# A change to a kernel

A Trainium2 kernel in raw Bass. Each change is traced through the code before it is run; then its result is given, and at the end why.

## The inputs

From the reference program:

~~~python
D_MODEL = 1024
BATCH = 1
SEQ = 256
DEPTH = 2
N_MEM = 256
DN_HEADS = 4
DN_DK = 128
DN_DV = 128
DN_CONV = 4
DN_CHUNK = 64
SWA_HEADS = 8
SWA_KV_HEADS = 2
SWA_DH = 64
WINDOW = 128
XA_HEADS = 4
XA_DH = 128
D_FF = 2816
N_BRANCH = 3
BRANCH_W = 512
DEEPNORM_ALPHA = (2 * DEPTH) ** 0.25
DEEPNORM_BETA = (8 * DEPTH) ** -0.25
LN_EPS = 1e-5
RMS_EPS = 1e-6
NEG_INF = -1e30
IN_SPLITS = (DN_HEADS * DN_DK, DN_HEADS * DN_DK, DN_HEADS * DN_DV, DN_HEADS, DN_HEADS,
             DN_HEADS * DN_DV, SWA_HEADS * SWA_DH, SWA_KV_HEADS * SWA_DH, SWA_KV_HEADS * SWA_DH,
             XA_HEADS * XA_DH, N_BRANCH * D_MODEL)
D_IN = sum(IN_SPLITS)
VALUE_SEGMENTS = (2, 8)
GROUP_WIDTH = D_MODEL // 4
N_GROUPS = 5
MIX_WIDTH = N_GROUPS * GROUP_WIDTH
POOL_WINDOWS = (2, 4, 8, 16)
POOL_CH = GROUP_WIDTH // len(POOL_WINDOWS)
CONV_WIDTH = 31
SHORT_CONV_WIDTH = 3
DIFF_HEADS = 4
DIFF_HEAD_DIM = GROUP_WIDTH // (2 * DIFF_HEADS)
MEM_HEADS = 4
Q_BLOCK = 128
PEER_HEADS = 8
def setup_inputs(seed=0):
    out = dict(first_inputs(seed))
    for name, value in second_inputs(seed + 1).items():
        if name != "x":
            out[name + "_2"] = value
    return out
def setup_inputs(seed=0):
    import zlib
    import numpy as np
    out = dict(_drawn_inputs(seed))
    spreads = {}
    factors = {'mem': 4.434,
     'mem_ln_g': 8.0,
     'mem_ln_b': 8.0,
     'dn_a_log': 2.8,
     'dn_norm_w': 8.0,
     'swa_sinks': 8.0,
     'w_mem_kv': 3.291,
     'conv_ln_g_2': 5.393,
     'conv_ln_b_2': 5.619,
     'diff_qk_norm_2': 5.92,
     'diff_subln_2': 6.026,
     'mem_norm_2': 4.252,
     'mem_qk_norm_2': 4.002,
     'group_norm_2': 2.775,
     'norm_ffn_2': 7.8}
    for name, (base, spread) in spreads.items():
        noise = np.random.default_rng([zlib.crc32(name.encode()), seed]).standard_normal(out[name].shape)
        drawn = base * np.exp(spread * noise) if base else spread * noise
        out[name] = __import__('jax').numpy.asarray(drawn.astype(out[name].dtype))
    for name, factor in factors.items():
        out[name] = (out[name] * factor).astype(out[name].dtype)
    return out
~~~

## The kernel

This version passes the check below. Parts that the changes do not touch are left out, as marked.

~~~python
import math
from contextlib import ExitStack
import numpy as np
import concourse.bass as bass
from concourse import mybir
F32 = mybir.dt.float32
U32 = mybir.dt.uint32
ALU = mybir.AluOpType
ACT = mybir.ActivationFunctionType
AX = mybir.AxisListType
P = 128
D = 1024
KC = D // P
T = 256
TT = T // P
DEPTH = 2
F = 2816
FC = F // P
HEADS = 4
CHUNK = 64
SW_HEADS = 8
SW_DH = 64
ALPHA = (2 * DEPTH) ** 0.25
# ... lines 24 to 26 left out
BLOCKS = 16
SLAB = BLOCKS * P
RING = 3
BANKS = 3
GU_SLABS = FC
DOWN_SLABS = KC * FC // BLOCKS
# ... lines 33 to 38 left out
OUT_SLABS = 4
FFN1_AT = 0
MEM_AT = FFN1_AT + GU_SLABS + DOWN_SLABS
WIN_AT = MEM_AT + MEM_SLABS
BR_AT = WIN_AT + WIN_SLABS
OUT_AT = BR_AT + BR_SLABS
FFN2_AT = OUT_AT + OUT_SLABS
MEM_STATS_AT, GB_AT = 4, 12
SLABS = FFN2_AT + GU_SLABS + DOWN_SLABS
# ... lines 48 to 53 stand in the diff
CONST_AT = {name: P * i for i, name in enumerate(CONSTS)}
CHUNK_COL = P * len(CONSTS)
CONST_COLS = CHUNK_COL + 2
LN_G, LN_B = 0, 3 * KC
# ... lines 58 to 63 left out
PRM_COLS = SINKS + SW_HEADS
class Signal:
    def __init__(self, sem, per_layer, before=0):
        self.sem, self.per_layer, self.before = sem, per_layer, before
    def at(self, layer, n):
        return layer * self.per_layer + (self.before + n)
class Steps:
    def __init__(self, eng, sem):
        self.eng, self.sem, self.n = eng, sem, 0
    def did(self, instruction):
        instruction.then_inc(self.sem, 1)
        self.n += 1
    def join(self):
        self.eng.wait_ge(self.sem, self.n)
def signals_of(nc, stack, prefix=""):
    def sem(name):
        return stack.enter_context(nc.semaphore(prefix + name))
    def sig(name, per_layer, before=0):
        return Signal(sem(name), per_layer, before)
    def in_turn(name, *counts):
        one, at, all_ = sem(name), 0, sum(counts)
# ... lines 85 to 90 left out
def first_block(nc, stack, bank, x_tok, x_in, x_rows, stream, wba, params, mem_rows, mem_ln, ln_rows, consts):
    sem, sig, in_turn = signals_of(nc, stack)
    with ExitStack() as ctx:
        def sb(name, *shape):
            return ctx.enter_context(nc.sbuf_tensor(name, [P, *shape], F32))
        stat = bank[7]
        x = sb("x", KC, T)
        ring = sb("ring", RING, BLOCKS, P)
        hid = sb("hid", 24 * T)
        arena = sb("arena", 24 * T)
# ... lines 101 to 103 left out
        prm_all = sb("prm", DEPTH, PRM_COLS)
        wba_all = sb("wba_sb", DEPTH, KC * 2 * HEADS)
        memln = sb("memln", 2 * KC)
# ... lines 107 to 110 left out
        mem_n = sb("mem_n", KC, T)
        hidden = hid[:, 0:FC * T].rearrange("p (j t) -> p j t", t=T)
# ... lines 113 to 120 left out
        kT = sb("kT", HEADS, T)
        qT = sb("qT", HEADS, T)
        z = sb("z", HEADS, T)
        xaq = sb("xaq", HEADS, T)
        swq = sb("swq", HEADS, T)
# ... lines 126 to 132 left out
        dec = sb("dec", TT, HEADS, P)
        at_ = sb("at_", TT, HEADS, P)
        lt = sb("lt", TT, HEADS, P)
        X = sb("X", TT, HEADS, P)
        Y = sb("Y", TT, HEADS, P)
        Q = sb("Q", TT, HEADS, P)
        qkT = sb("qkT", TT, HEADS, P)
        kbe = sb("kbe", TT, HEADS, P)
        gb = ktail[:, :, :, :, :].rearrange("p a j h c -> p (a j h c)").rearrange("p (r d) -> p r d", d=D)
        vb = sb("vb", TT, HEADS, P)
        qdec = sb("qdec", TT, HEADS, P)
        o_dn = kT
        o_xa = sb("o_xa", HEADS, T)
        silu_sb = o_sw
        sm = sb("sm", 8, 16)
        vT = Q[:, :, :, :].rearrange("p a h c -> p (a h c)").rearrange("p (h t) -> p h t", t=T)
        gU = X
        bdiag = Y
        u_sb = dec
        wT = X
        v_new = Q[:, 0]
# ... lines 154 to 159 stand in the diff
        mem_loaded = sem("mem_loaded")
        gb_loaded = sig("gb_loaded", 48)
        slab_loaded = [sig(f"slab_loaded{k}", 16 * (SLABS // RING)) for k in range(RING)]
# ... lines 163 to 169 stand in the diff
        z_dve = sig("z_dve", 6, 2)
        z_act = sig("z_act", 6)
        zT_done = sig("zT_done", 6, 2)
        x_dve = sig("x_dve", 6, 2)
        x_act = sig("x_act", 6, 2)
        x_tok_ready = sig("x_tok_ready", 6)
# ... lines 176 to 217 left out
        def sync(sp, during_last):
# ... lines 219 to 223 left out
            sp.dma_start(x[:, :, :], x_in).then_inc(x_loaded, 16)
            for n in range(RING):
                fetch(n)
            sp.dma_start(y, mem_rows).then_inc(mem_loaded, 16)
            sp.dma_start(memln[:, :], mem_ln).then_inc(mem_loaded, 16)
            sp.dma_start(cst[:, :], consts).then_inc(in_loaded, 16)
            sp.dma_start(prm_all[:, :, :], params).then_inc(in_loaded, 16)
            sp.dma_start(wba_all[:, :, :], wba).then_inc(in_loaded, 16)
            sp.dma_start(x_tok[:, :, :], x_rows).then_inc(in_loaded, 16)
            for n in range(RING, DEPTH * SLABS):
                fetch(n)
                early = n - ((DEPTH - 1) * SLABS + FFN2_AT + 6)
                if 0 <= early < EARLY_LOADS:
                    if early == 0:
                        sp.wait_ge(slab_done.sem, slab_done.at(DEPTH - 1, FFN2_AT))
                    during_last(sp, early)
        def tensor(pe, during_last):
            mm = nc.tensor.matmul
            def slab(l, s):
                pe.wait_ge(slab_loaded[s % RING].sem, slab_loaded[s % RING].at(l, 16 * (s // RING + 1)))
                return ring[:, s % RING]
# ... lines 245 to 250 left out
            def x_waits(l, n, tt):
                pe.wait_ge(x_dve.sem, x_dve.at(l, 2 * n + tt + 1))
# ... lines 253 to 259 stand in the diff
                for c in range(KC):
                    last = nc.tensor.transpose(bank[b + c // 4][:, (c % 4) * P:(c % 4) * P + P],
                                               src[:, tt, c * P:c * P + P], c_("ident"))
                last.then_inc(zT_done.sem, 1)
            def by_rows(l, n, lhs, chunks, at, ready):
                slabs = chunks // 2
                def part(w, r, tt, half):
                    k = 2 * w + r
                    return mm(bank[3 + 2 * tt + half][:, :], lhs[:, k, tt * P:tt * P + P],
                              rows(w)[:, r * D + half * HALF:r * D + half * HALF + HALF],
                              start=(k == 0), stop=(k == chunks - 1))
# ... lines 271 to 280 left out
                tail = range(slabs - LAST, slabs)
                for w in tail:
                    slab(l, at + w)
                    for half in range(2):
# ... lines 285 to 287 left out
                        if w == tail[-1]:
                            last.then_inc(acc_done.sem, 1)
# ... lines 290 to 293 left out
                for w in tail[1:]:
                    for r in range(2):
                        last = part(w, r, 1, 0)
                last.then_inc(acc_done.sem, 1)
                if l < DEPTH - 1 or n < 2:
                    to_channels(l, n, 0, y)
                for w in tail[1:]:
# ... lines 301 to 311 stand in the diff
                        n = 2 * f - 1
                        for tt in range(TT):
                            if tt == 1:
                                to_channels(l, n, 1, y)
                            x_waits(l, n, tt)
                            for half in range(2):
                                for k in range(KC):
# ... lines 319 to 344 stand in the diff
                    for kk in range(4):
                        k = 4 * s + kk
                        for mt in range(TT):
                            last = mm(bank[2 if mt == 0 else 0][:, :], mem_n[:, k, mt * P:mt * P + P],
# ... lines 349 to 351 left out
                x_waits(l, 0, 1)
                pe.wait_ge(in_loaded, IN_ALL)
# ... lines 354 to 359 left out
                def project(w):
                    weights = slab(l, WIN_AT + w)
# ... lines 362 to 366 left out
                    if w != 12:
                        two_tiles(out, weights, x).then_inc(slab_done.sem, 1)
# ... lines 369 to 424 left out
                def gate_half(i):
# ... lines 426 to 430 left out
                    weights = ring[:, (WIN_AT + w) % RING]
# ... lines 432 to 630 left out
                for r in range(3 * KC):
# ... lines 632 to 634 left out
                    if r % 2 == 0 and use >= BANKS:
                        pe.wait_ge(mg_read.sem, mg_read.at(l, 2 * (use - BANKS) + 2))
                    for k in range(4):
                        last = mm(bank[use % BANKS][:, (r % 2) * T:(r % 2) * T + T], w4[:, 4 * (r % 4) + k, :],
                                  branch[r % 3][:, k, :], start=(k == 0), stop=(k == 3))
                    if r % 4 == 3:
                        last.then_inc(slab_done.sem, 1)
# ... lines 642 to 648 stand in the diff
                step.did(fn(eps[:, 2:3], eps[:, 0:1], ACT.Sqrt))
                step.join()
            def root(l, n, tt):
                act.wait_ge(ln_var.sem, ln_var.at(l, 2 * n + tt + 1))
                fn(sd[:, tt, 0:1], mv[:, tt, 1:2], ACT.Sqrt, bias=eps[:, 0:1]).then_inc(ln_std.sem, 1)
            def scaled(l, n, tt):
                root(l, n, tt)
# ... lines 656 to 665 stand in the diff
                act.wait_ge(in_loaded, IN_ALL)
# ... lines 667 to 685 stand in the diff
                root_table()
# ... lines 687 to 702 stand in the diff
                act.wait_ge(ba_done.sem, ba_done.at(l, 1))
                ba = stat[:, 0:4 * HEADS].rearrange("p (t n) -> p t n", t=TT)
# ... lines 705 to 718 left out
                def silu_tile(t):
                    act.wait_ge(conv_done.sem, conv_done.at(l, t + 1))
                    fn((kT, qT, vT)[t // 4][:, t % 4, :], conv[:, t % 2, :], ACT.Silu).then_inc(silu_done.sem, 1)
# ... lines 722 to 844 left out
                for h in range(SW_HEADS):
                    for qt in range(TT):
                        a, b = (0, P) if qt == 0 else (P, 3 * P)
                        n = SW_HEADS * qt + h
                        part = prob[:, h * 3 * P + a:h * 3 * P + b]
# ... lines 850 to 875 left out
                gate_sigmoid(7)
# ... lines 877 to 888 stand in the diff
                part = slice(half * HALF, half * HALF + HALF)
                step.join()
                v_stats = v.bn_stats(parts_bn[:, tt, half, :], y[:, tt, part])
                step.did(v_stats)
            def sums(l, n, tt):
                step.join()
                v.bn_aggr(mv[:, tt, :], parts_bn[:, tt, :, :]).then_inc(ln_var.sem, 1)
            def residual(l, n, tt, half, end):
                if l == 0 and n == 0:
                    dve.wait_ge(in_loaded, IN_ALL)
# ... lines 899 to 905 stand in the diff
                step.did(v.scalar_tensor_tensor(y[:, tt, part], x_tok[:, tt, part], ALPHA, bank[3 + 2 * tt + half][:, :],
                                                ALU.mult, ALU.add))
                half_sums(tt, half)
            def over_root(l, n, tt):
                dve.wait_ge(ln_std.sem, ln_std.at(l, 2 * n + tt + 1))
                step.did(v.reciprocal(sd[:, tt, 1:2], sd[:, tt, 0:1]))
                step.join()
            def scaled(l, n, tt, width):
                v.tensor_scalar(y[:, tt, 0:width], y[:, tt, 0:width], mv[:, tt, 0:1], sd[:, tt, 1:2], ALU.subtract,
                                ALU.mult).then_inc(z_dve.sem, 1)
            def scale_tile(l, n, tt):
                sums(l, n, tt)
                over_root(l, n, tt)
# ... lines 919 to 931 stand in the diff
                residual(l, n, 0, 0, end)
                residual(l, n, 0, 1, end)
                scale_tile(l, n, 0)
                if l == DEPTH - 1 and n == 2:
# ... lines 936 to 946 stand in the diff
                dve.wait_ge(gb_loaded.sem, gb_loaded.at(DEPTH - 1, 48))
                dve.wait_ge(z_dve.sem, z_dve.at(DEPTH - 1, 4 + tt + 1))
                row = x_tok[:, tt, 0:HALF]
                step.did(v.tensor_tensor(row, y[:, tt, 0:HALF], gb[:, 0, 0:HALF], ALU.mult))
                step.join()
                v.tensor_tensor(row, row, gb[:, 1, 0:HALF], ALU.add).then_inc(rows_by_dve, 1)
            def ffn(l, f, at):
                for j in range(GU_SLABS):
# ... lines 955 to 974 stand in the diff
            step.did(v.memset(vz[:, :, :, :], 0.0))
            step.did(v.memset(eps[:, 0:1], LN_EPS))
            step.did(v.memset(eps[:, 1:2], RMS_EPS))
            step.join()
# ... lines 979 to 986 stand in the diff
                                prm[:, DT_BIAS:DT_BIAS + HEADS].unsqueeze(1).broadcast_to([P, TT, HEADS]),
                                ALU.add).then_inc(a_shifted.sem, 1)
                dve.wait_ge(a_exp.sem, a_exp.at(l, 1))
                v.tensor_scalar(tiny[:, 3, :], tiny[:, 2, :], 1.0, None, ALU.add).then_inc(a_plus1.sem, 1)
# ... lines 991 to 1024 left out
                for t in range(3 * HEADS):
# ... lines 1026 to 1029 left out
                    src, acc = pad[:, w % 3, t % 2, :], conv[:, t % 2, :]
# ... lines 1031 to 1191 left out
                s3 = prob[:, 0:SW_HEADS * 3 * P].rearrange("p (h k) -> p h k", k=3 * P)
# ... lines 1193 to 1221 left out
                for r in range(3 * KC):
# ... lines 1223 to 1226 left out
                    dst = merged[:, j, :] if n == 0 else conv[:, j % 2, :]
                    v.tensor_tensor(dst, gates[:, r, :], half, ALU.mult).then_inc(mg_read.sem, 1)
                    if n > 0:
                        dve.wait_ge(mg_read.sem, mg_read.at(l, r + 1))
                        last = v.tensor_tensor(merged[:, j, :], merged[:, j, :], conv[:, j % 2, :], ALU.add)
                        if n == 1:
                            step.did(last)
                            step.join()
# ... lines 1235 to 1243 stand in the diff
                for n in range(3):
                    pool.wait_ge(gb_loaded.sem, gb_loaded.at(l, 16 * (n + 1)))
                    for tt in range(TT):
# ... lines 1247 to 1249 left out
                        part = slice(HALF if final else 0, D)
# ... lines 1251 to 1253 left out
                        g.tensor_tensor(row, row, gb[:, 1, part], ALU.add).then_inc(rows_by_pool if final else x_tok_ready.sem, 1)
# ... lines 1255 to 1270 left out
OUT_ORDER = (G_POOL, G_DIFF, G_MEM, G_SHORT, G_CONV)
# ... lines 1272 to 1321 left out
def second_block(nc, stack, bank, x_tok, stream, params, mem_rows, consts, keys, ffn_rows, peer_uv, out, rows_by_dve, rows_by_pool,
                 first_ident):
    sem, sig, in_turn = signals_of(nc, stack, "b_")
    with ExitStack() as ctx:
        def sb(name, *shape, dt=F32):
            return ctx.enter_context(nc.sbuf_tensor(name, [P, *shape], dt))
        stat = bank[7]
        edged = GT * (POOL_EDGE + T + POOL_EDGE)
        arena = sb("arena2", 68 * T + 3 * edged)
# ... lines 1331 to 1354 left out
        ring = sb("ring2", RING2, BLOCKS, P)
# ... lines 1356 to 1398 left out
        mem_loaded = sem("mem_loaded")
        in_loaded = sem("in_loaded")
# ... lines 1401 to 1407 left out
        slab_loaded = [sem(f"slab_loaded{k}") for k in range(RING2)]
        slab_done = sig("slab_done", SLABS2, RING2)
# ... lines 1410 to 1510 left out
            def slab(l, s):
                n = l * SLABS2 + s
                pe.wait_ge(slab_loaded[n % RING2], 16 * (n // RING2 + 1))
                return ring[:, n % RING2]
            def to_channels(l, n, tt):
                b = t_banks(l, n, tt)
                if n == 0:
                    pe.wait_ge(xz_dve.sem, xz_dve.at(l, tt + 1))
                    pe.wait_ge(xz_act.sem, xz_act.at(l, tt + 1))
                else:
                    pe.wait_ge(tok_ready.sem, tok_ready.at(l, tt + 1))
                for c in range(KC):
                    last = tr(bank[b[c // 4]][:, (c % 4) * P:(c % 4) * P + P], tok[:, tt, c * P:c * P + P], c_("ident"))
                last.then_inc(t_done.sem, 1)
# ... lines 1525 to 1690 left out
                def part(s, r, tt, half):
                    w = ring[:, (l * SLABS2 + S_OUT + s) % RING2].rearrange("p b n -> p (b n)")
                    return mm(bank[OUT_BANK[tt][half]][:, :], cat[:, 2 * OUT_ORDER[s] + r, tt * P:tt * P + P],
                              w[:, r * D + half * HALF:r * D + half * HALF + HALF],
                              start=(s == 0 and r == 0), stop=(s == N_GROUPS - 1 and r == 1))
# ... lines 1696 to 1852 left out
            def root_table():
                step.did(fn(eps[:, 2:3], eps[:, 0:1], ACT.Sqrt))
                step.join()
            def over_root(l, tt):
                act.wait_ge(r_ready.sem, r_ready.at(l, tt + 1))
                fn(tok[:, tt, HALF:D], x_tok[:, tt, HALF:D], ACT.Copy, scale=ss[:, tt, 2:3]).then_inc(xz_act.sem, 1)
            def by_channel(l, n, tt):
                act.wait_ge(t_done.sem, t_done.at(l, 2 * n + tt + 1))
                b = t_banks(l, n, tt)[1]
                if n == 0:
                    for c in range(4, KC):
                        last = fn(xn[:, c, tt * P:tt * P + P], bank[b][:, (c - 4) * P:(c - 4) * P + P], ACT.Copy,
                                  scale=prm[:, M_NORM + c:M_NORM + c + 1])
                else:
                    last = fn(xn[:, 4:8, tt * P:tt * P + P], bank[b][:, :].rearrange("p (c t) -> p c t", c=4), ACT.Copy)
                last.then_inc(xn_act.sem, 1)
# ... lines 1869 to 2058 left out
            def over_root(l, n, tt):
                dve.wait_ge(rms_std.sem, rms_std.at(l, 2 * n + tt + 1))
                v.reciprocal(ss[:, tt, 2:3], ss[:, tt, 1:2]).then_inc(r_ready.sem, 1)
                dve.wait_ge(r_ready.sem, r_ready.at(l, 2 * n + tt + 1))
                if n == 0:
                    v.tensor_scalar(tok[:, tt, 0:HALF], x_tok[:, tt, 0:HALF], ss[:, tt, 2:3], None, ALU.mult).then_inc(xz_dve.sem, 1)
                else:
                    stt(tok[:, tt, :], x_tok[:, tt, :], ss[:, tt, 2:3], gffn, ALU.mult, ALU.mult).then_inc(tok_ready.sem, 1)
# ... lines 2067 to 2302 left out
                def product(n):
                    tt, k, slot = n // TOPK % TT, n % TOPK, n % SLOTS
                    loaded = row_loaded[slot]
                    dve.wait_ge(loaded.sem, loaded.at(l, 16 * (n // SLOTS + 1)))
                    u = row_slot(n)[:, 0:D]
                    v.tensor_tensor_reduce(u, u, tok[:, tt, :], 1.0, 0.0, ALU.mult, ALU.add,
                                           dots[:, tt, k:k + 1]).then_inc(u_used.sem, 1)
# ... lines 2310 to 2400 left out
        for at, name in ((FFN1_AT, "ffn1"), (FFN2_AT, "ffn2")):
# ... lines 2402 to 2461 left out
        at = {S_POOL: 0, S_CONV: 256, S_GATE: 512, S_DQ: 768, S_DK: 1024, S_H: 1536, S_BG: 1792, S_CG: 2048, S_UM: 2304}
# ... lines 2463 to 2476 left out
        for at, name in ((M_NORM, "norm_mix_2"), (M_MEM, "mem_norm_2"), (M_PSCALE, "pool_scale_2"),
                         (M_CG, "conv_ln_g_2"), (M_CB, "conv_ln_b_2"), (M_GROUP, "group_norm_2")):
            cols = by_partition(a[name][l])
            o[:, at:at + cols.shape[1]] = cols
        for at, name, taps in ((M_DW, "conv_dw_2", TAPS), (M_SW, "sconv_w_2", S_TAPS)):
            o[:, at:at + GT * taps] = np.asarray(a[name][l]).reshape(taps, GT, P).transpose(2, 1, 0).reshape(P, GT * taps)
        for at, g in ((M_DQ, a["diff_qk_norm_2"][l][0]), (M_DK, a["diff_qk_norm_2"][l][1]), (M_SUB, a["diff_subln_2"][l]),
                      (M_MQ, a["mem_qk_norm_2"][l][0]), (M_MK, a["mem_qk_norm_2"][l][1])):
# ... lines 2485 to 2503 left out
        half = [np.minimum(t + w // 2, T) - np.maximum(t - w // 2, 0) for w in (2 << (2 * i), 4 << (2 * i))]
# ... lines 2505 to 2518 left out
        bank = [ctx.enter_context(nc.psum_tensor(f"bank{i}", [P, 512], F32)) for i in range(8)]
        x_tok = ctx.enter_context(nc.sbuf_tensor("x_tok", [P, TT, D], F32))
# ... lines 2521 to 2526 left out
        act_step, dve_step, pool_step = (ctx.enter_context(nc.semaphore(n)) for n in ("act_step", "dve_step", "pool_step"))
# ... lines 2528 to 2562 left out
~~~

## The check

Each version is built for the chip and then run in the instruction-level simulator with its race detector on. The run must end, and the outputs must be finite and agree with the reference within bounds. A version can fail by a data race, a semaphore race, a deadlock, NaN or inf, wrong values, a read of memory that it has not written, or a refusal by the build. The simulator fills memory that was never written with NaN and refuses most reads of bytes that still belong to an earlier tile.

## Change 1, to the kernel above

~~~diff
--- before.py
+++ after.py
@@ -48,6 +48,13 @@
 assert SLABS % RING == 0
 LAST = 3
 HALF = 512
+W_SLABS = GU_SLABS + DOWN_SLABS
+W_X, W_Y = (0, 1, 7), (6, 5, 2)
+W_ACC = {1: 0, 2: 1, 6: 3, 3: 4, 5: 6, 7: 5, 4: 2}
+LN_BANK = 3
+ACC_AT = (0, 6, 9)
+def seven_products(l, f):
+    return l < DEPTH - 1 or f == 0
 LEVELS = (1, 2, 4, 8, 16, 32)
 CONSTS = ["ident", "ones", "mean_dv", "cum", "same_chunk", "chunk0", "chunk1", "decay_bias"]
 CONSTS += [f"level{b}" for b in LEVELS] + ["sw_first", "sw_prev", "sw_own"]
@@ -154,6 +161,23 @@
         states = (Q[:, 1], sb("state_odd", HEADS, P))
         def c_(name, n=P):
             return cst[:, CONST_AT[name]:CONST_AT[name] + n]
+        def by_tile(t):
+            return t[:, :, :, :].rearrange("p a h c -> p (a h c)")
+        def by_head(t):
+            return t[:, :, :].rearrange("p h t -> p (h t)")
+        t_space = ((by_tile(dec), by_tile(at_)), (by_tile(lt), by_tile(X)), (by_head(z), by_head(o_xa)))
+        x_space = (by_tile(Y), by_tile(Q))
+        h_space = (by_tile(qkT), by_tile(kbe), by_tile(vb), by_tile(qdec), by_head(xaq), by_head(swq))
+        r_space = (by_head(kT), by_head(qT))
+        p1_sum, u2_sum, u3_sum = (arena[:, n * T:n * T + HALF] for n in (16, 18, 20))
+        def weight_sum(i, q):
+            return t_space[i % 3][(q - 1) // 2][:, (q - 1) % 2 * HALF:(q - 1) % 2 * HALF + HALF]
+        def x_sum(q):
+            return x_space[(q - 1) // 2][:, (q - 1) % 2 * HALF:(q - 1) % 2 * HALF + HALF].rearrange("p (k t) -> p k t", t=P)
+        def hidden_sums(pair, q):
+            return h_space[pair // 2].rearrange("p (a q t) -> p a q t", a=2, q=4)[:, :, q - 1, :]
+        def outputs_of(j):
+            return r_space[j % 2].rearrange("p (b t) -> p b t", t=P)
         in_loaded = sem("in_loaded")
         IN_ALL = 64
         x_loaded = sem("x_loaded")
@@ -163,7 +187,12 @@
         slab_done = sig("slab_done", SLABS, RING)
         silu_ready = sig("silu_ready", 2 * FC)
         hid_ready = sig("hid_ready", 2 * FC, BANKS)
-        acc_done = sig("acc_done", 9)
+        p1_copied = sig("p1_copied", 2 * (FC + 1))
+        gu_summed = sig("gu_summed", 2 * FC)
+        t_ready = sig("t_ready", 2 * W_SLABS)
+        xs_ready = sig("xs_ready", 8)
+        hs_ready = sig("hs_ready", 12)
+        acc_done = sig("acc_done", 15)
         ln_var = sig("ln_var", 6, 2)
         ln_std = sig("ln_std", 6, 2)
         ln_shift = sig("ln_shift", 6)
@@ -253,7 +282,7 @@
                 pe.wait_ge(x_act.sem, x_act.at(l, 2 * n + tt + 1))
             def to_channels(l, n, tt, src):
                 of_memory = l == 0 and n < 0
-                b = (3 if of_memory else 1) + 2 * tt
+                b = LN_BANK
                 pe.wait_ge(z_dve.sem, z_dve.at(l, 2 * n + tt + 1))
                 if not of_memory:
                     pe.wait_ge(z_act.sem, z_act.at(l, 2 * n + tt + 1))
@@ -301,11 +330,119 @@
                     for r in range(2):
                         last = part(w, r, 1, 1)
                     last.then_inc(slab_done.sem, 1)
+            def ffn_by_seven(l, f, at):
+                n, first = 2 * f - 1, l == 0 and f == 0
+                def free(j):
+                    if j >= BANKS:
+                        pe.wait_ge(gu_summed.sem, gu_summed.at(l, f * FC + j - BANKS + 1))
+                def first_tile(j):
+                    w, out = slab(l, at + j), bank[W_X[j % BANKS]]
+                    free(j)
+                    for at_k, lo in ((0, 0), (KC // 2, P)):
+                        for k in range(KC // 2):
+                            mm(out[:, lo:lo + P], w[:, at_k + k, :], x[:, at_k + k, 0:P], start=(k == 0), stop=(k == KC // 2 - 1))
+                def both_tiles(j):
+                    w, out_x, out_y = ring[:, (at + j) % RING], bank[W_X[j % BANKS]], bank[W_Y[j % BANKS]]
+                    free(j)
+                    pe.wait_ge(t_ready.sem, t_ready.at(l, f * W_SLABS + j + 1))
+                    def t_of(q):
+                        return weight_sum(j, q).rearrange("p (k n) -> p k n", n=P)
+                    def product(out, weights, rhs):
+                        for k in range(KC // 2):
+                            last = mm(out, weights[:, k, :], rhs[:, k, :], start=(k == 0), stop=(k == KC // 2 - 1))
+                        return last
+                    def sum_ready(m):
+                        if j == 0:
+                            pe.wait_ge(xs_ready.sem, xs_ready.at(l, 4 * f + m))
+                    product(out_y[:, 3 * P:4 * P], t_of(4), x[:, KC // 2:KC, P:T])
+                    sum_ready(1)
+                    product(out_y[:, P:2 * P], t_of(3), x_sum(3))
+                    sum_ready(2)
+                    product(out_y[:, 0:P], t_of(1), x_sum(1))
+                    sum_ready(3)
+                    product(out_x[:, 2 * P:3 * P], t_of(2), x_sum(2))
+                    sum_ready(4)
+                    product(out_y[:, 2 * P:3 * P], w[:, 3 * KC // 2:2 * KC, :], x_sum(4)).then_inc(slab_done.sem, 1)
+                if not first:
+                    x_waits(l, n, 0)
+                first_tile(0)
+                first_tile(1)
+                if not first:
+                    to_channels(l, n, 1, y)
+                first_tile(2)
+                if not first:
+                    x_waits(l, n, 1)
+                for j in range(GU_SLABS):
+                    if j >= BANKS:
+                        first_tile(j)
+                    both_tiles(j)
+                    if first and j == GU_SLABS // 2:
+                        pe.wait_ge(in_loaded, IN_ALL)
+                        to_channels(0, -1, 0, y)
+                    if first and j == GU_SLABS // 2 + 1:
+                        x_waits(0, -1, 0)
+                        to_channels(0, -1, 1, y)
+                if first:
+                    x_waits(0, -1, 1)
+                def product(w, i):
+                    pair = ring[:, (at + GU_SLABS + w) % RING].rearrange("p b n -> p (b n)")
+                    lo, hi = hidden[:, 2 * w, :], hidden[:, 2 * w + 1, :]
+                    if i == 1:
+                        lhs, rhs = lo[:, 0:P], pair[:, 0:HALF]
+                    elif i == 2:
+                        lhs, rhs = hi[:, 0:P], pair[:, D:D + HALF]
+                    elif i == 3:
+                        lhs, rhs = hidden_sums(w, 4)[:, w % 2, :], pair[:, D + HALF:2 * D]
+                    elif i == 4:
+                        lhs, rhs = hi[:, P:T], weight_sum(GU_SLABS + w, 4)
+                    else:
+                        q = {5: 1, 6: 2, 7: 3}[i]
+                        lhs, rhs = hidden_sums(w, q)[:, w % 2, :], weight_sum(GU_SLABS + w, q)
+                    return mm(bank[W_ACC[i]][:, :], lhs, rhs, start=(w == 0), stop=(w == DOWN_SLABS - 1))
+                def down_ready(w):
+                    slab(l, at + GU_SLABS + w)
+                    pe.wait_ge(hs_ready.sem, hs_ready.at(l, 6 * f + w // 2 + 1))
+                    pe.wait_ge(t_ready.sem, t_ready.at(l, f * W_SLABS + GU_SLABS + w + 1))
+                pe.wait_ge(gu_summed.sem, gu_summed.at(l, f * FC + GU_SLABS - 1))
+                for w in range(DOWN_SLABS - LAST):
+                    down_ready(w)
+                    product(w, 6)
+                    product(w, 3)
+                    product(w, 2)
+                    product(w, 7)
+                    product(w, 4)
+                    if w == 0:
+                        pe.wait_ge(gu_summed.sem, gu_summed.at(l, f * FC + GU_SLABS))
+                    product(w, 1)
+                    product(w, 5).then_inc(slab_done.sem, 1)
+                tail = range(DOWN_SLABS - LAST, DOWN_SLABS)
+                for w in tail:
+                    down_ready(w)
+                    last = product(w, 1)
+                last.then_inc(acc_done.sem, 1)
+                for w in tail:
+                    last = product(w, 6)
+                last.then_inc(acc_done.sem, 1)
+                for w in tail:
+                    last = product(w, 2)
+                last.then_inc(acc_done.sem, 1)
+                for w in tail:
+                    last = product(w, 5)
+                last.then_inc(acc_done.sem, 1)
+                for w in tail:
+                    last = product(w, 3)
+                last.then_inc(acc_done.sem, 1)
+                for w in tail:
+                    last = product(w, 7)
+                    if w == tail[-1]:
+                        last.then_inc(acc_done.sem, 1)
+                    product(w, 4).then_inc(slab_done.sem, 1)
+                to_channels(l, 2 * f, 0, y)
             def ffn(l, f, at):
                 for j in range(GU_SLABS):
                     w = slab(l, at + j)
                     out = bank[j % BANKS]
-                    if j > 0 or (l == 0 and f == 0):
+                    if j > 0:
                         pe.wait_ge(hid_ready.sem, hid_ready.at(l, f * FC + j - BANKS + 1))
                         two_tiles(out, w, x).then_inc(slab_done.sem, 1)
                     else:
@@ -319,26 +456,19 @@
                                     last = mm(out[:, half * T + tt * P:half * T + tt * P + P], w[:, half * KC + k, :],
                                               x[:, k, tt * P:tt * P + P], start=(k == 0), stop=(k == KC - 1))
                         last.then_inc(slab_done.sem, 1)
-                    if l == 0 and f == 0 and j == GU_SLABS // 2:
-                        pe.wait_ge(in_loaded, IN_ALL)
-                        to_channels(0, -1, 0, y)
-                        to_channels(0, -1, 1, y)
-                    if l == DEPTH - 1 and f == 1:
-                        during_last(pe, j)
+                    during_last(pe, j)
                 def ready(k):
                     pe.wait_ge(hid_ready.sem, hid_ready.at(l, f * FC + k + 1))
-                if l == 0 and f == 0:
-                    x_waits(0, -1, 1)
                 by_rows(l, 2 * f, hidden, FC, at + GU_SLABS, ready)
             pe.wait_ge(x_loaded, 16)
             for l in range(DEPTH):
-                ffn(l, 0, FFN1_AT)
+                ffn_by_seven(l, 0, FFN1_AT)
                 for s in range(2):
                     w = slab(l, MEM_AT + s)
                     two_tiles(bank[s], w, mem_n).then_inc(slab_done.sem, 1)
                     if s == 0:
+                        x_waits(l, 0, 0)
                         to_channels(l, 0, 1, y)
-                        x_waits(l, 0, 0)
                 pe.wait_ge(mem_evac.sem, mem_evac.at(l, 1))
                 for s in range(2):
                     w = slab(l, MEM_AT + 2 + s)
@@ -642,7 +772,10 @@
                 def merged_ready(k):
                     pe.wait_ge(mg_ready.sem, mg_ready.at(l, k + 1))
                 by_rows(l, 1, merged, KC, OUT_AT, merged_ready)
-                ffn(l, 1, FFN2_AT)
+                if seven_products(l, 1):
+                    ffn_by_seven(l, 1, FFN2_AT)
+                else:
+                    ffn(l, 1, FFN2_AT)
         def scalar(act, step, during_last):
             fn = nc.scalar.activation
             def root_table():
@@ -656,10 +789,10 @@
                 act.wait_ge(ln_shift.sem, ln_shift.at(l, 2 * n + tt + 1))
                 fn(y[:, tt, HALF:D], y[:, tt, HALF:D], ACT.Identity, bias=sd[:, tt, 2:3],
                    scale=sd[:, tt, 1:2]).then_inc(z_act.sem, 1)
-            def by_channel(l, n, tt, b, dst, gain, shift):
+            def by_channel(l, n, tt, dst, gain, shift):
                 act.wait_ge(zT_done.sem, zT_done.at(l, 2 * n + tt + 1))
                 for c in range(KC // 2, KC):
-                    last = fn(dst[:, c, tt * P:tt * P + P], bank[b + 1][:, (c % 4) * P:(c % 4) * P + P], ACT.Identity,
+                    last = fn(dst[:, c, tt * P:tt * P + P], bank[LN_BANK + 1][:, (c % 4) * P:(c % 4) * P + P], ACT.Identity,
                               bias=shift[:, c:c + 1], scale=gain[:, c:c + 1])
                 last.then_inc(x_act.sem, 1)
             def norm_params(l, n):
@@ -667,19 +800,30 @@
                 return (prm_all[:, l, LN_G + n * KC:LN_G + n * KC + KC], prm_all[:, l, LN_B + n * KC:LN_B + n * KC + KC])
             def rows_of_gain(l, n):
                 act.dma_start(gb, ln_rows[3 * l + n]).then_inc(gb_loaded.sem, 16)
+            def ffn_by_seven(l, f, at):
+                for j in range(GU_SLABS):
+                    act.wait_ge(slab_done.sem, slab_done.at(l, at + j + 1))
+                    fn(outputs_of(j)[:, 7, :], bank[W_X[j % BANKS]][:, 0:P], ACT.Copy).then_inc(p1_copied.sem, 1)
+                    act.wait_ge(gu_summed.sem, gu_summed.at(l, f * FC + j + 1))
+                    fn(silu_sb[:, j % BANKS, :].rearrange("p (a t) -> p a t", a=TT), outputs_of(j)[:, 0:4:2, :],
+                       ACT.Silu).then_inc(silu_ready.sem, 1)
+                    if l == 0 and f == 0 and j == MEM_STATS_AT:
+                        for tt in range(TT):
+                            root(0, -1, tt)
+                    if l == 0 and f == 0 and 0 <= j - GU_SLABS // 2 < TT:
+                        act.wait_ge(mem_loaded, 32)
+                        by_channel(0, -1, j - GU_SLABS // 2, mem_n, memln[:, 0:KC], memln[:, KC:2 * KC])
+                    if j == GB_AT:
+                        act.wait_ge(x_tok_ready.sem, x_tok_ready.at(l, 4 * f))
+                        rows_of_gain(l, 2 * f)
+                act.wait_ge(acc_done.sem, acc_done.at(l, ACC_AT[2 * f] + 1))
+                fn(p1_sum, bank[W_ACC[1]][:, :], ACT.Copy).then_inc(p1_copied.sem, 1)
+                root_table()
             def ffn(l, f, at):
                 for j in range(GU_SLABS):
                     act.wait_ge(slab_done.sem, slab_done.at(l, at + j + 1))
                     fn(silu_sb[:, j % BANKS, :], bank[j % BANKS][:, 0:T], ACT.Silu).then_inc(silu_ready.sem, 1)
-                    if l == 0 and f == 0 and j == MEM_STATS_AT:
-                        for tt in range(TT):
-                            root(0, -1, tt)
-                    if l == 0 and f == 0 and j == GU_SLABS // 2:
-                        act.wait_ge(mem_loaded, 32)
-                        for tt in range(TT):
-                            by_channel(0, -1, tt, 3 + 2 * tt, mem_n, memln[:, 0:KC], memln[:, KC:2 * KC])
-                    if l == DEPTH - 1 and f == 1:
-                        during_last(act, j)
+                    during_last(act, j)
                     if j == GB_AT:
                         act.wait_ge(x_tok_ready.sem, x_tok_ready.at(l, 4 * f))
                         rows_of_gain(l, 2 * f)
@@ -687,16 +831,16 @@
             act.wait_ge(zeroed, 1)
             for l in range(DEPTH):
                 prm = prm_all[:, l]
-                ffn(l, 0, FFN1_AT)
+                ffn_by_seven(l, 0, FFN1_AT)
                 scaled(l, 0, 0)
-                by_channel(l, 0, 0, 1, x, *norm_params(l, 0))
+                by_channel(l, 0, 0, x, *norm_params(l, 0))
                 scaled(l, 0, 1)
                 for s in range(2):
                     act.wait_ge(slab_done.sem, slab_done.at(l, MEM_AT + s + 1))
                     fn(kmem[:, 2 * s:2 * s + 2, :].rearrange("p h t -> p (h t)"), bank[s][:, :],
                        ACT.Copy).then_inc(mem_evac.sem, 1)
                     if s == 0:
-                        by_channel(l, 0, 1, 3, x, *norm_params(l, 0))
+                        by_channel(l, 0, 1, x, *norm_params(l, 0))
                 act.wait_ge(slab_done.sem, slab_done.at(l, MEM_AT + 4))
                 for mt in range(TT):
                     fn(vmem[:, mt, :], bank[2 if mt == 0 else 0][:, :], ACT.Copy).then_inc(mem_evac.sem, 1)
@@ -877,12 +1021,15 @@
                 root_table()
                 for tt in range(TT):
                     scaled(l, 1, tt)
-                    by_channel(l, 1, tt, 1 + 2 * tt, x, *norm_params(l, 1))
-                ffn(l, 1, FFN2_AT)
+                    by_channel(l, 1, tt, x, *norm_params(l, 1))
+                if seven_products(l, 1):
+                    ffn_by_seven(l, 1, FFN2_AT)
+                else:
+                    ffn(l, 1, FFN2_AT)
                 for tt in range(TT):
                     scaled(l, 2, tt)
                     if l < DEPTH - 1:
-                        by_channel(l, 2, tt, 1 + 2 * tt, x, *norm_params(l, 2))
+                        by_channel(l, 2, tt, x, *norm_params(l, 2))
         def vector(dve, step, during_last):
             v = nc.vector
             def half_sums(tt, half):
@@ -899,7 +1046,7 @@
                 else:
                     dve.wait_ge(x_tok_ready.sem, x_tok_ready.at(l, 2 * n + tt - 1))
                 if tt + half < 2:
-                    dve.wait_ge(acc_done.sem, acc_done.at(l, 3 * n + 2 * tt + half + 1))
+                    dve.wait_ge(acc_done.sem, acc_done.at(l, ACC_AT[n] + 2 * tt + half + 1))
                 else:
                     dve.wait_ge(slab_done.sem, slab_done.at(l, end))
                 part = slice(half * HALF, half * HALF + HALF)
@@ -919,13 +1066,132 @@
                 v.scalar_tensor_tensor(sd[:, tt, 2:3], mv[:, tt, 0:1], -1.0, sd[:, tt, 1:2], ALU.mult,
                                        ALU.mult).then_inc(ln_shift.sem, 1)
                 scaled(l, n, tt, HALF)
-            def by_channel(l, n, tt, b, dst, gain, shift):
+            def by_channel(l, n, tt, dst, gain, shift):
                 dve.wait_ge(zT_done.sem, zT_done.at(l, 2 * n + tt + 1))
                 for c in range(KC // 2):
-                    last = v.tensor_scalar(dst[:, c, tt * P:tt * P + P], bank[b][:, c * P:c * P + P], gain[:, c:c + 1],
+                    last = v.tensor_scalar(dst[:, c, tt * P:tt * P + P], bank[LN_BANK][:, c * P:c * P + P], gain[:, c:c + 1],
                                            shift[:, c:c + 1], ALU.mult, ALU.add)
                 last.then_inc(x_dve.sem, 1)
-            def norm(l, n, end):
+            def weight_sums(l, f, at, i):
+                slab = at + i
+                loaded = slab_loaded[slab % RING]
+                dve.wait_ge(loaded.sem, loaded.at(l, 16 * (slab // RING + 1)))
+                if i >= 3:
+                    dve.wait_ge(slab_done.sem, slab_done.at(l, slab - 2))
+                w = ring[:, slab % RING].rearrange("p b n -> p (b n)")
+                b11, b_1, b_2, b22 = (w[:, n * HALF:n * HALF + HALF] for n in range(4))
+                b12, b21 = (b_2, b_1) if i < GU_SLABS else (b_1, b_2)
+                t1, t2, t3, t4 = (weight_sum(i, q) for q in range(1, 5))
+                step.did(v.tensor_tensor(t1, b12, b11, ALU.subtract))
+                step.did(v.tensor_tensor(t3, b22, b12, ALU.subtract))
+                dve.wait_ge(step.sem, step.n - 1)
+                step.did(v.tensor_tensor(t2, b22, t1, ALU.subtract))
+                step.join()
+                v.tensor_tensor(t4, b21, t2, ALU.subtract).then_inc(t_ready.sem, 1)
+            def x_sums(l, f):
+                n = 2 * f - 1
+                if l == 0 and f == 0:
+                    dve.wait_ge(x_loaded, 16)
+                else:
+                    for tt in range(TT):
+                        dve.wait_ge(x_dve.sem, x_dve.at(l, 2 * n + tt + 1))
+                        dve.wait_ge(x_act.sem, x_act.at(l, 2 * n + tt + 1))
+                a11, a12 = x[:, 0:KC // 2, 0:P], x[:, KC // 2:KC, 0:P]
+                a21, a22 = x[:, 0:KC // 2, P:T], x[:, KC // 2:KC, P:T]
+                v.tensor_tensor(x_sum(3), a11, a21, ALU.subtract).then_inc(xs_ready.sem, 1)
+                v.tensor_tensor(x_sum(1), a21, a22, ALU.add).then_inc(xs_ready.sem, 1)
+                dve.wait_ge(xs_ready.sem, xs_ready.at(l, 4 * f + 2))
+                v.tensor_tensor(x_sum(2), x_sum(1), a11, ALU.subtract).then_inc(xs_ready.sem, 1)
+                dve.wait_ge(xs_ready.sem, xs_ready.at(l, 4 * f + 3))
+                v.tensor_tensor(x_sum(4), a12, x_sum(2), ALU.subtract).then_inc(xs_ready.sem, 1)
+            def pair_sums(l, f, g):
+                end = min(4 * g + 4, FC)
+                pairs = (end - 4 * g) // 2
+                dve.wait_ge(hid_ready.sem, hid_ready.at(l, f * FC + end))
+                a11, a12 = hidden[:, 4 * g:end:2, 0:P], hidden[:, 4 * g + 1:end:2, 0:P]
+                a21, a22 = hidden[:, 4 * g:end:2, P:T], hidden[:, 4 * g + 1:end:2, P:T]
+                s1, s2, s3, s4 = (hidden_sums(2 * g, q)[:, 0:pairs, :] for q in range(1, 5))
+                step.did(v.tensor_tensor(s1, a21, a22, ALU.add))
+                step.did(v.tensor_tensor(s3, a11, a21, ALU.subtract))
+                dve.wait_ge(step.sem, step.n - 1)
+                step.did(v.tensor_tensor(s2, s1, a11, ALU.subtract))
+                step.join()
+                v.tensor_tensor(s4, a12, s2, ALU.subtract).then_inc(hs_ready.sem, 1)
+            def ffn_by_seven(l, f, at):
+                if l == 0 and f == 0:
+                    weight_sums(l, f, at, 0)
+                x_sums(l, f)
+                weight_sums(l, f, at, 1)
+                for j in range(GU_SLABS):
+                    r, out_x, out_y = outputs_of(j), bank[W_X[j % BANKS]], bank[W_Y[j % BANKS]]
+                    def pairs(b):
+                        return b.rearrange("p (a t) -> p a t", a=2)
+                    dve.wait_ge(p1_copied.sem, p1_copied.at(l, f * (FC + 1) + j + 1))
+                    step.did(v.tensor_tensor(r[:, 0:8:4, :], r[:, 7, :].unsqueeze(1).broadcast_to([P, 2, P]),
+                                             pairs(out_x[:, P:3 * P]), ALU.add))
+                    step.join()
+                    step.did(v.tensor_tensor(r[:, 5:7, :], r[:, 4, :].unsqueeze(1).broadcast_to([P, 2, P]),
+                                             pairs(out_y[:, 0:2 * P]), ALU.add))
+                    step.join()
+                    step.did(v.tensor_tensor(r[:, 3, :], r[:, 6, :], out_y[:, 0:P], ALU.add))
+                    v.tensor_tensor(r[:, 1:3, :], r[:, 5:7, :], pairs(out_y[:, 2 * P:4 * P]), ALU.add).then_inc(gu_summed.sem, 1)
+                    weight_sums(l, f, at, j + 2)
+                    dve.wait_ge(silu_ready.sem, silu_ready.at(l, f * FC + j + 1))
+                    v.scalar_tensor_tensor(pairs(hidden[:, j, :]), pairs(silu_sb[:, j % BANKS, :]), 0.5, r[:, 1:4:2, :], ALU.mult,
+                                           ALU.mult).then_inc(hid_ready.sem, 1)
+                    if j % 4 == 3 or j == GU_SLABS - 1:
+                        pair_sums(l, f, j // 4)
+                    if l == 0 and f == 0:
+                        memory_norm(j)
+                for i in range(GU_SLABS + 2, W_SLABS):
+                    weight_sums(l, f, at, i)
+            def norm_by_seven(l, n, end, before_last=None):
+                dve.wait_ge(in_loaded, IN_ALL)
+                gain = prm_all[:, l, LN_G + n * KC:LN_G + n * KC + KC]
+                shift = prm_all[:, l, LN_B + n * KC:LN_B + n * KC + KC]
+                if not (l == 0 and n == 0):
+                    dve.wait_ge(x_tok_ready.sem, x_tok_ready.at(l, 2 * n))
+                def part(of, tt, half):
+                    return of[:, tt, half * HALF:half * HALF + HALF]
+                def done(m):
+                    dve.wait_ge(acc_done.sem, acc_done.at(l, ACC_AT[n] + m))
+                def from_x(tt, half, add):
+                    step.did(v.scalar_tensor_tensor(part(y, tt, half), part(x_tok, tt, half), ALPHA, add, ALU.mult, ALU.add))
+                def plus(tt, half, add):
+                    step.join()
+                    step.did(v.tensor_tensor(part(y, tt, half), part(y, tt, half), add, ALU.add))
+                def acc(i):
+                    return bank[W_ACC[i]][:, :]
+                dve.wait_ge(p1_copied.sem, p1_copied.at(l, (n // 2 + 1) * (FC + 1)))
+                from_x(0, 0, p1_sum)
+                done(2)
+                step.did(v.tensor_tensor(u2_sum, p1_sum, acc(6), ALU.add))
+                step.join()
+                from_x(0, 1, u2_sum)
+                done(3)
+                plus(0, 0, acc(2))
+                half_sums(0, 0)
+                done(4)
+                plus(0, 1, acc(5))
+                done(5)
+                plus(0, 1, acc(3))
+                half_sums(0, 1)
+                scale_tile(l, n, 0)
+                from_x(1, 1, acc(5))
+                done(6)
+                step.did(v.tensor_tensor(u3_sum, u2_sum, acc(7), ALU.add))
+                plus(1, 1, u3_sum)
+                half_sums(1, 1)
+                by_channel(l, n, 0, x, gain, shift)
+                dve.wait_ge(slab_done.sem, slab_done.at(l, end))
+                from_x(1, 0, acc(4))
+                plus(1, 0, u3_sum)
+                half_sums(1, 0)
+                scale_tile(l, n, 1)
+                if before_last is not None:
+                    before_last()
+                by_channel(l, n, 1, x, gain, shift)
+            def norm(l, n, end, before_last=None):
                 dve.wait_ge(in_loaded, IN_ALL)
                 gain = prm_all[:, l, LN_G + n * KC:LN_G + n * KC + KC]
                 shift = prm_all[:, l, LN_B + n * KC:LN_B + n * KC + KC]
@@ -936,11 +1202,13 @@
                     last_rows(0)
                 residual(l, n, 1, 0, end)
                 if l < DEPTH - 1 or n < 2:
-                    by_channel(l, n, 0, 1, x, gain, shift)
+                    by_channel(l, n, 0, x, gain, shift)
                 residual(l, n, 1, 1, end)
                 scale_tile(l, n, 1)
+                if before_last is not None:
+                    before_last()
                 if l < DEPTH - 1 or n < 2:
-                    by_channel(l, n, 1, 3, x, gain, shift)
+                    by_channel(l, n, 1, x, gain, shift)
                 else:
                     last_rows(1)
             def last_rows(tt):
@@ -955,20 +1223,19 @@
                     dve.wait_ge(silu_ready.sem, silu_ready.at(l, f * FC + j + 1))
                     v.scalar_tensor_tensor(hidden[:, j, :], silu_sb[:, j % BANKS, :], 0.5, bank[j % BANKS][:, T:2 * T], ALU.mult,
                                            ALU.mult).then_inc(hid_ready.sem, 1)
-                    if l == 0 and f == 0 and j == MEM_STATS_AT:
-                        dve.wait_ge(mem_loaded, 32)
-                        for tt in range(TT):
-                            for half in range(2):
-                                half_sums(tt, half)
-                            sums(0, -1, tt)
-                        for tt in range(TT):
-                            over_root(0, -1, tt)
-                            scaled(0, -1, tt, D)
-                    if l == 0 and f == 0 and j == GU_SLABS // 2:
-                        for tt in range(TT):
-                            by_channel(0, -1, tt, 3 + 2 * tt, mem_n, memln[:, 0:KC], memln[:, KC:2 * KC])
-                    if l == DEPTH - 1 and f == 1:
-                        during_last(dve, j)
+                    during_last(dve, j)
+            def memory_norm(j):
+                if j == MEM_STATS_AT:
+                    dve.wait_ge(mem_loaded, 32)
+                    for tt in range(TT):
+                        for half in range(2):
+                            half_sums(tt, half)
+                        sums(0, -1, tt)
+                    for tt in range(TT):
+                        over_root(0, -1, tt)
+                        scaled(0, -1, tt, D)
+                if 0 <= j - GU_SLABS // 2 < TT:
+                    by_channel(0, -1, j - GU_SLABS // 2, mem_n, memln[:, 0:KC], memln[:, KC:2 * KC])
             dve.sem_inc(hid_ready.sem, BANKS)
             step.did(v.memset(pad[:, :, :, 0:CONV_TAPS - 1], 0.0))
             step.did(v.memset(kz[:, :, :], 0.0))
@@ -979,8 +1246,8 @@
             dve.sem_inc(zeroed, 1)
             for l in range(DEPTH):
                 prm = prm_all[:, l]
-                ffn(l, 0, FFN1_AT)
-                norm(l, 0, MEM_AT)
+                ffn_by_seven(l, 0, FFN1_AT)
+                norm_by_seven(l, 0, MEM_AT)
                 dve.wait_ge(ba_done.sem, ba_done.at(l, 1))
                 ba = stat[:, 0:4 * HEADS].rearrange("p (t n) -> p t n", t=TT)
                 v.tensor_tensor(tiny[:, 1, :].rearrange("p (t n) -> p t n", t=TT), ba[:, :, HEADS:2 * HEADS],
@@ -1235,9 +1502,14 @@
                         else:
                             last.then_inc(mg_ready.sem, 1)
                             dve.wait_ge(mg_ready.sem, mg_ready.at(l, j + 1))
-                norm(l, 1, FFN2_AT)
-                ffn(l, 1, FFN2_AT)
-                norm(l, 2, SLABS)
+                if seven_products(l, 1):
+                    norm(l, 1, FFN2_AT, lambda: weight_sums(l, 1, FFN2_AT, 0))
+                    ffn_by_seven(l, 1, FFN2_AT)
+                    norm_by_seven(l, 2, SLABS, lambda: weight_sums(l + 1, 0, FFN1_AT, 0))
+                else:
+                    norm(l, 1, FFN2_AT)
+                    ffn(l, 1, FFN2_AT)
+                    norm(l, 2, SLABS)
         def gpsimd(pool, step):
             g = nc.gpsimd
             for l in range(DEPTH):
~~~

### Trace

1. The diff in order.
- Constants: W_SLABS = 22+11 = 33; bank maps W_X (0,1,7), W_Y (6,5,2), W_ACC; LN_BANK 3; ACC_AT.
- Scratch aliases: T sums on dec/at_, lt/X, z/o_xa. x sums on Y, Q. Hidden sums on qkT, kbe, vb, qdec, xaq, swq. Outputs on kT/qT. p1/u2/u3 in arena 16T..22T.
- Semaphores p1_copied, gu_summed, t_ready, xs_ready, hs_ready; acc_done 9 to 15 per layer.
- PE: to_channels always to banks 3,4; new ffn_by_seven; ffn kept for l=1, f=1; the MEM section swaps x_waits and to_channels.
- ACT: P1 copy, SiLU on SBUF, by_channel without b.
- DVE: weight_sums, x_sums, pair_sums, norm_by_seven, before_last, memory_norm.

2. Algebra, gate/up. `b12, b21 = (b_2, b_1)` fits 16 blocks: gate k0-3, gate k4-7, up k0-3, up k4-7. T1=B12-B11, T2=B22-T1, T3=B22-B12, T4=B21-T2. S3=A11-A21, S1=A21+A22, S2=S1-A11, S4=A12-S2. Bank X holds P1 | P2 | P6; bank Y holds P5 | P7 | P3 | P4. DVE forms slot 0=P1+P2, 4=P1+P6, 5=+P5, 6=+P7, 3=slot6+P5, 1=slot5+P3, 2=slot6+P4. With T4 negated, C21=U3+P4 is right. SiLU reads `0:4:2` (gate, both tiles); the product reads `1:4:2` (up, both tiles), with 0.5 kept. Correct.

3. Algebra, down. A slab is two rows of 1024, so b_1=B12 and b_2=B21, as the else branch says. Product 3 uses S4 with `pair[D+HALF:2D]`, product 4 uses hi[P:T] with T4, and 5, 6, 7 use q=1, 2, 3. The norm gives (0,0)=P1+P2, (0,1)=U2+P5+P3, (1,1)=P5+U3, (1,0)=P4+U3. Correct. In pair_sums g=5, end=22 and pairs=1; w=10 reads a=0, the half that was written.

4. Does `start` damage another group? The Trainium skill's PSUM page says first_mm clears bits, not data, over the bank and quadrants. In both_tiles every group closes before the next opens in that bank, and down products have a bank each with start only at w=0. No open group is cleared.

5. Bank reuse in the gate/up loop. At j=3, free waits gu_summed 1. That increment is on the last DVE read of banks 0 and 6, after p1_copied 1, so ACT's read is done too. j=21 uses banks 0 and 6, j=20 banks 7 and 2, j=19 banks 1 and 5. Down waits gu_summed 21 before banks 3,4,1,5,2, and gu_summed 22 before banks 0 and 6. Closed exactly.

6. Tail banks. acc_done increments follow P1,P6,P2,P5,P3,P7; slab_done follows P4. ACT copies bank 0 after the first, while PE goes on to banks 3,1,6,4,5,2. DVE reads bank 3 at 2, 1 at 3, 6 at 4, 4 at 5, 5 at 6, and bank 2 after slab_done(end). Do the transposes into 3,4 meet a reader? to_channels waits z_dve of tile 0, issued after acc(6) and acc(3) were read. Next writers: MEM slab 0 writes bank 0, whose copy DVE had awaited; slab 1 writes bank 1, read before z. Bank 2 comes after to_channels tile 1, which needs z of tile 1, after acc(4). In layer 1, both_tiles(0) writes bank 6 after the same z. Closed.

7. LN_BANK shared by both tiles: does tile 1 overwrite tile 0 unread? n=0: `x_waits(l, 0, 0)` now precedes to_channels tile 1. n=1 and n=2: ffn_by_seven has `x_waits(l, n, 0)` first. ffn for l=1, f=1 has x_waits at tt=0 before to_channels at tt=1. Memory: x_waits(0,-1,0) at j=12. by_rows writes tile 0 into 3,4 after z, so residual reads of 3,4 are over, while its remaining parts use bank 6. Down then starts after x_waits tile 1. Closed.

8. Scratch T slots. For i>=3, weight_sums waits `slab_done.at(l, slab - 2)`, which is slab i-3 finished. i=0 of the next ffn replaces i=30, after slab_done(end). For f=1 the old contents of dec, at_ were last used before the merge, which DVE saw finish through acc_done. Is a ring slab refilled while DVE reads it? PE waits t_ready before the slab_done on that slab, gate/up and down alike, so the fetch is ordered after DVE.

9. RAW inside DVE. The Trainium skill's Vector page warns that DRAIN does not make a read-after-write safe. t2 reads t1 after `wait_ge(step.sem, step.n - 1)`; t4 reads t2 after join. r[3] has no join of its own, but weight_sums(j+2) waits past it before the hidden product. r[1] is covered by gu_summed to ACT to silu_ready. u3 and from_x(1,1) precede plus, which joins. pair_sums waits hid_ready for its inputs, x_sums waits xs_ready. Closed. Every two-input DVE op that the diff adds has at most one PSUM input and all start at partition 0.

10. Output buffers alternate j%2. ACT's slot 7 at j=2 follows gu_summed 2, after DVE's read at j=0. DVE's slots 0,4 at j=2 follow silu_ready 2, after SiLU 0. silu_sb slot j%3 is rewritten after gu_summed j+1, behind product j-1. Closed.

11. Counts. p1_copied: 23 per ffn, norm waits (n//2+1)*23 = 23 or 46. t_ready: 66 in layer 0, then the before_last sum of layer 1 makes 67 = at(1,1). xs 4f+m, hs 6f+6, gu 22 each agree; layer 1 runs only f=0, with nothing after it to disturb. acc_done: 6+3+6; in layer 1, n=2 adds 3 and residual waits 10,11,12 of that layer. x_dve.at(1,-1)=7 is l=0, n=2, tile 0. z_act.at(1,0)=6. Fine.

12. Deadlock? PE both_tiles(j) needs t_ready j+1, made in DVE trip j-2 behind slab j-2's result. weight_sums(j+2) needs that slab loaded, hence slab j-1 done, already implied by p1_copied j+1. Down: i=23 comes in trip 21 after gu_summed 22, which PE needs at w=0; i=25 needs w=0 done; i=30..32 load after w=5..7 are done, and the tail starts at w=8. Memory: at j=11 PE transposes tile 0, ACT and DVE consume in their trip 11, PE waits for it after both_tiles(12), whose t_ready 13 came in trip 10. before_last loads need only finished slabs. No cycle.

13. WAR on y and x_tok: norm_by_seven waits x_tok_ready.at(l, 2n), both Pool tiles of the previous norm. At l=0, n=0 PE's read of the memory y precedes acc_done, and in_loaded covers x_tok. x is rewritten after z of a norm that follows all PE reads and x_sums.

14. Where do p1_sum, u2_sum, u3_sum lie against y, pad, merged in arena? Those alias lines are left out, so nothing printed shows a clash. The printed zeroed-once buffers pad, kz, vz are not named among the borrowed ones. u3's last read precedes ln_shift of tile 1, which ACT's later writes follow.

15. Precision: seven products in fp32 add only a small rounding growth. The second block's top-k choice could feel it, a small residual risk.

16. No fault follows from the printed lines. The riskiest access is the down products' reuse of banks 0 and 6, still read in trip 21; `pe.wait_ge(gu_summed.sem, gu_summed.at(l, f * FC + GU_SLABS))` closes it. What remains open is the hidden arena layout and tolerance. The forecast is a pass.

Verdict before the run: it passes the check (chance of passing: 82 in 100).

### Result

The version passed the check. It also gave the right result on a Trainium2 chip.

## Why change 1 passed

A near version failed with a data race:

~~~text
PsumBankConflict: PSUM bank conflict (core 0): Activation READ(bank0) and the earlier DVE READ(bank0) both use PSUM bank 0, partitions 0-31, and nothing orders them: the earlier instruction is DVE instruction #294 and engine Activation is only synchronized with DVE instructions through #293.
[cut]
~~~

From that version to this one:

~~~diff
--- before.py
+++ after.py
@@ -1163,8 +1163,7 @@
                 def acc(i):
                     return bank[W_ACC[i]][:, :]
-                done(1)
-                from_x(0, 0, acc(1))
+                dve.wait_ge(p1_copied.sem, p1_copied.at(l, (n // 2 + 1) * (FC + 1)))
+                from_x(0, 0, p1_sum)
                 done(2)
-                dve.wait_ge(p1_copied.sem, p1_copied.at(l, (n // 2 + 1) * (FC + 1)))
                 step.did(v.tensor_tensor(u2_sum, p1_sum, acc(6), ALU.add))
                 step.join()
~~~

The easiest place to break is bank 0, which holds down product P1. ACT waits for `acc_done.at(l, ACC_AT[2 * f] + 1)` and then runs `fn(p1_sum, bank[W_ACC[1]][:, :], ACT.Copy)`. DVE needs the same sum.

The near version used `done(1)` and `from_x(0, 0, acc(1))`. DVE therefore waited for the same `acc_done` value and read the same bank, with nothing between the two engines. Its message names an Activation READ and a DVE READ of bank0, with Activation synchronized only through DVE #293 and the earlier read at #294. The pair is that copy and that `from_x`: the printed DVE compute instructions before the first norm number 293, which makes this `from_x` #294, and it is the only DVE read of bank 0 that the repair removes.

This version puts `dve.wait_ge(p1_copied.sem, p1_copied.at(l, (n // 2 + 1) * (FC + 1)))` first (23 for n=0, 46 for n=2) and reads `p1_sum` from SBUF. DVE never reads bank 0 in the norm, and the `acc(6)` sum also comes after that wait.

The rule is that two engines may not access one PSUM bank and quadrant unordered, two reads included. The simulator enforces it with this message. The Trainium skill's PSUM page states it for the chip, where colliding reads mostly get wrong data and status 1004.

The trace in hindsight. The forecast was right. Step 6 comes nearest the deciding place: it lists DVE's bank reads without bank 0 and notes the copy "DVE had awaited". Step 11 gives the wait values 23 and 46. Neither asks whether ACT and DVE could both read bank 0. Step 16 ranks banks 0 and 6 in trip 21 as riskiest instead.

Step 5 is inexact in "on the last DVE read of banks 0 and 6", if it is read as one instruction that reads both banks. The `gu_summed` instruction reads only bank 6 at j=0. Bank 0's last DVE read is the earlier `r[:, 0:8:4, :]` add, which a join covers, so the closure stands.

Step 14 rested on left-out alias lines and step 15 on a guess about tolerance. The pass settles both for this check, and the chip's result was right too.

To carry over. When a change makes one engine copy a PSUM bank out while another engine wants the same result, check that the two reads are ordered, for instance that the second waits for the copy and reads the SBUF copy; waiting only for the same matmul semaphore leaves two reads of one bank unordered.
